# A change to a kernel

A Trainium2 kernel in raw Bass. Each change is traced through the code before it is run; then its result is given, and at the end why.

## The inputs

From the reference program:

~~~python
D_MODEL = 1024
BATCH = 1
SEQ = 256
DEPTH = 2
CHUNK = 64
D_HEAD = 64
QBLOCK = 128
ROPE_THETA = 10000.0
EPS = 1e-6
A_HEADS = 4
A_DV = 2 * D_HEAD
B_HEADS = 8
B_LOOKBACK = 8
B_BAND = (B_LOOKBACK + 1) * CHUNK
B_MAX_REL = 256
B_REL_SIZE = CHUNK + B_MAX_REL
C_HEADS = 4
C_DV = 2 * D_HEAD
N_BRANCH = 3
D_FF = 2816
A_QK = A_HEADS * 2 * D_HEAD
A_V = A_HEADS * A_DV
B_QKV = B_HEADS * D_HEAD
C_QK = C_HEADS * D_HEAD
C_V = C_HEADS * C_DV
SPLITS = (A_QK, A_QK, A_V, B_QKV, B_QKV, B_QKV, C_QK, C_QK, C_V, C_V, N_BRANCH * D_MODEL)
IN_COLS = sum(SPLITS)
DEPTH_2 = 1
GRID_W = 64
CTX_LEN = 256
D_MIX = D_MODEL
F_WIDTH = D_MIX // 4
N_FGROUPS = 4
FGROUP_DIM = F_WIDTH // N_FGROUPS
SSD_WIDTH = D_MIX - F_WIDTH
SSD_HEAD_DIM = 64
SSD_HEADS = SSD_WIDTH // SSD_HEAD_DIM
SSD_GROUPS = 4
HEADS_PER_GROUP = SSD_HEADS // SSD_GROUPS
D_STATE = 128
BC_WIDTH = SSD_GROUPS * D_STATE
CONV_DIM = SSD_WIDTH + 2 * BC_WIDTH
D_CONV = 7
CHUNK_2 = 128
XBC_OFF = F_WIDTH + SSD_WIDTH
def setup_inputs(seed=0):
    out = dict(first_inputs(seed))
    for name, value in second_inputs(seed + 1).items():
        if name != "x":
            out[name + "_2"] = value
    return out
def setup_inputs(seed=0):
    import zlib
    import numpy as np
    out = dict(_drawn_inputs(seed))
    spreads = {}
    factors = {'ffn1_norm': 3.332,
     'a_q_norm': 4.504,
     'a_k_norm': 4.52,
     'a_lambda_q1': 4.159,
     'a_subln': 4.328,
     'b_q_norm': 8.0,
     'b_k_norm': 8.0,
     'c_out_norm': 16.975,
     'ffn2_norm': 4.953,
     'b_ada_2': 13.679,
     'g_post_mix_2': 23.712,
     'g_post_ffn_2': 23.832,
     'conv_b_2': 46.529,
     'd_skip_2': 46.222,
     'g_ssd_2': 23.336,
     'a_lambda_q2': 3.685,
     'b_rel_bias': 3.731,
     'ctx_2': 8.0,
     'c_ctx_2': 7.156,
     'g_pre_mix_2': 7.481,
     'g_pre_ffn_2': 6.224,
     'a_log_2': 3.793}
    for name, (base, spread) in spreads.items():
        noise = np.random.default_rng([zlib.crc32(name.encode()), seed]).standard_normal(out[name].shape)
        drawn = base * np.exp(spread * noise) if base else spread * noise
        out[name] = __import__('jax').numpy.asarray(drawn.astype(out[name].dtype))
    for name, factor in factors.items():
        out[name] = (out[name] * factor).astype(out[name].dtype)
    return out
~~~

## The kernel

This version passes the check below. Parts that the changes do not touch are left out, as marked.

~~~python
import math
from contextlib import ExitStack
import numpy as np
import concourse.bass as bass
from concourse import mybir
F32 = mybir.dt.float32
F32R = mybir.dt.float32r
ALU = mybir.AluOpType
ACT = mybir.ActivationFunctionType
AX = mybir.AxisListType
P = 128
D = 1024
# ... lines 13 to 17 left out
FC = DFF // P
FI = FC // 2
# ... lines 20 to 23 left out
FFN_SLABS = 3 * FI
# ... lines 25 to 44 left out
def ada_of(f, i):
    return ADA_FFN * f + i - 2 if f < N_ADA // ADA_FFN and 2 <= i < 2 + ADA_FFN else None
ORDER = (("dt", 0), ("conv", 0), ("uz", 0), ("uz", 1), ("conv", 1), ("conv", 2), ("conv", 3), ("conv", 4), ("conv", 5),
# ... lines 48 to 50 left out
N_CTX = 6
# ... lines 52 to 54 left out
def weight_stream():
    after = {}
    for f in range(len(FFN_AT)):
        for i in range(1, FI):
            if ada_of(f, i) is not None:
                after[FFN_AT[f] + 3 * i - 1] = (True, ada_of(f, i))
            if ctx_of(f, i) is not None:
# ... lines 62 to 72 left out
def at_least(eng, sem, n):
    if n > 0:
        eng.wait_ge(sem, n)
def down_at(i):
    return 3 * i + 4 if i < FI - 1 else FFN_SLABS - 1
class Steps:
    def __init__(self, eng, sem):
        self.eng, self.sem, self.n = eng, sem, 0
    def done(self, ins):
        self.n += 1
        ins.then_inc(self.sem, 1)
        self.eng.wait_ge(self.sem, self.n)
PV = {}
_at = 0
for _name, _n in (("a_qk", 128), ("a_qk_swapped", 128), ("b_qk", 128), ("lambdas", 256),
                  ("subln", 128), ("c_out", 512), ("lam", 2)):
    PV[_name] = (_at, _at + _n)
    _at += _n
PVN = _at
PC = {}
_at = 0
for _name, _n in (("b_ada", 6 * KT), ("g_pre_mix", KT), ("g_post_mix", KT), ("g_pre_ffn", KT),
                  ("g_post_ffn", KT), ("conv_w", 14 * 7), ("conv_b", 14), ("d_skip", 6), ("g_ssd", 6),
                  ("dt_bias", 24), ("a_log", 24)):
    PC[_name] = (_at, _at + _n)
    _at += _n
PCN = _at
TAPS = 7
ROW = 64
NH = 12
NG = 4
XC = 6
NCONV = 14
AH, BH, CH = 4, 8, 4
LOWEST = -43.0
ACT_SET = "natural_log_exp_and_others"
NEG = -1.0e30
RB = 258
def build_program(nc, t):
    ctx = ExitStack()
    base = [1280]
    def at(name, shape, dtype, offset):
        return nc.alloc_sbuf_tensor_at(name, shape, dtype, offset=offset)
    def sb(name, shape, dtype=F32):
        size = 4 * int(np.prod(shape[1:]))
        base[0] += (size + 31) // 32 * 32
        return at(name, shape, dtype, base[0] - (size + 31) // 32 * 32)
    def operand_base():
        base[0] += (192 - base[0]) % 256
        return base[0]
    ring0 = base[0]
    assert ring0 % 256 == 0
    raw = sb("raw", [P, NS, SLAB])
    wlo = at("wlo", [P, NS, SLAB], F32R, ring0)
    whi = sb("whi", [P, NS, SLAB], F32R)
    xT = sb("xT", [P, KT, S])
    gains_all = sb("gains_all", [P, 3 * DEPTH * KT])
    hhi0 = operand_base()
    hhi = sb("hhi", [P, KT, S], F32R)
# ... lines 132 to 137 stand in the diff
    sel = sb("sel", [P, 32])
    mods_raw = sb("mods_raw", [P, 2 * N_ADA, 2])
    ada_turned = sb("ada_turned", [P, 64])
    f0 = base[0]
    base[0] += 8192
    t_gate = at("t_gate", [P, 512], F32, f0)
    t_up = at("t_up", [P, 512], F32, f0 + 2048)
    t_exp = at("t_exp", [P, 512], F32, f0 + 4096)
    t_hid = at("t_hid", [P, 512], F32, f0 + 6144)
    var = at("var", [P, RB], F32, f0 + 4096)
    rsq0 = at("rsq0", [P, RB], F32, f0 + 4096 + 1056)
    rsq1 = at("rsq1", [P, RB], F32, f0 + 4096 + 2112)
    score1 = at("score1", [P, 8, S], F32, f0)
    yc_sq = at("yc_sq", [P, 1024], F32, f0)
    merged = at("merged", [P, KT, S], F32, f0)
    rscale = sb("rscale", [P, RB])
    g0 = operand_base()
    gate_sig = sb("gate_sig", [P, 3 * KT, S])
    relbias = at("relbias", [P, BH, S], F32, g0 + 4 * 2 * KT * S)
    a0 = base[0]
    qkA = sb("qkA", [P, ST, 2, 512])
    ada_rows = at("ada_rows", [P, 256], F32, a0)
    gx = at("gx", [P, 2, 512], F32, a0)
    y_a = at("y_a", [P, ST, 512], F32, a0)
    y_c = at("y_c", [P, ST, 512], F32, a0 + 4096)
    b0 = base[0]
    qkB = sb("qkB", [P, ST, 2, 512])
    y_b = at("y_b", [P, ST, 512], F32, b0)
    c0 = base[0]
    qkC = sb("qkC", [P, ST, 2, 256])
    t0 = base[0]
    tmp = sb("tmp", [P, 2, 1024])
    score0 = at("score0", [P, 8, P], F32, t0 + 4096)
    sq = at("sq", [P, KT, S], F32, t0)
    for first in (hhi0, g0, a0, c0, t0, base[0]):
        assert first % 256 == 192, first
    hid_hi, hid_lo = ([at(f"hid_{part}{b}", [P, 2, S], F32R, at_b + 2048 * j) for b, at_b in enumerate((c0, base[0]))]
                      for j, part in enumerate(("hi", "lo")))
    qkT = sb("qkT", [P, 8, S])
    sqB = at("sqB", [P, 2, 1024], F32, base[0])
    pT = sb("pT", [P, 16, P])
    pTC = at("pTC", [P, CH, 2, S], F32, base[0] - 8192)
    yT_hi = at("yT_hi", [P, 12, S], F32R, t0)
    yT_lo = at("yT_lo", [P, 12, S], F32R, t0 + 12288)
    v0 = base[0]
    assert v0 % 256 == 192
    h1hi = sb("h1hi", [P, KT, S], F32R)
    h1lo = sb("h1lo", [P, KT, S], F32R)
    vA, vB, vC, gC = (at(name, [P, ST, 512], F32, hhi0 + 4096 * j) for j, name in enumerate(("vA", "vB", "vC", "gC")))
    m_hi = at("m_hi", [P, KT, S], F32R, hhi0)
    m_lo = at("m_lo", [P, KT, S], F32R, hhi0 + 8192)
    pv = sb("pv", [P, PVN])
    rope_cos = sb("rope_cos", [P, ST, HD])
    rope_sin = sb("rope_sin", [P, ST, HD])
    cosg = sb("cosg", [P, ST, 2, HD])
    sing = sb("sing", [P, ST, 2, HD])
    decay = sb("decay", [P, CH, S])
    small = sb("small", [P, 256])
    assert base[0] <= 229344, base[0]
    e0 = base[0]
# ... lines 198 to 201 left out
    assert base[0] <= 229344, base[0]
# ... lines 203 to 266 left out
    ps = ctx.enter_context(nc.psum_tensor("ps", [P, 8, 512], F32))
# ... lines 268 to 286 left out
    gate_scaled, gate_evac, sig_ready, hid_ready, hid_hi_ready, hid_lo_ready = (
        sem(n) for n in ("gate_scaled", "gate_evac", "sig_ready", "hid_ready", "hid_hi_ready", "hid_lo_ready"))
# ... lines 289 to 307 left out
    mods_evac, mods_summed, rows_evac = sem("mods_evac"), sem("mods_summed"), sem("rows_evac")
# ... lines 309 to 313 left out
    cdt_done, csums_done, h0_ready = (
        sem(n) for n in ("cdt_done", "csums_done", "h0_ready"))
# ... lines 316 to 386 left out
    def _(pool):
# ... lines 388 to 427 left out
        for j in range(N_CTX):
# ... lines 429 to 431 left out
            for h in range(2):
                c = 2 * j + h
                if 1 <= c <= 10:
                    cols = slice(h * S, (h + 1) * S)
                    dst = cxs_t[:, c - 1, :] if c <= XC else cb_t[:, c - 1 - XC, :]
                    ins = pool.tensor_tensor(dst, cpost[:, j % 2, cols], ccex[:, j % 2, cols], ALU.mult)
# ... lines 438 to 479 left out
    def _(act):
# ... lines 481 to 501 left out
        def ada_evacuate(a, bank):
            ada_used(act, a)
            at_least(act, mods_summed, a)
            act.activation(ada_rows[:, :], ps[:, bank, 0:256], ACT.Copy).then_inc(rows_evac, 1)
# ... lines 506 to 515 left out
        def ffn(g0, f):
            def gate_sigmoid(i):
                act.wait_ge(gate_scaled, f * FI + i + 1)
                sigmoid(t_exp[:, :]).then_inc(sig_ready, 1)
            def hidden_hi(i):
                act.wait_ge(hid_ready, f * FI + i + 1)
# ... lines 522 to 526 left out
            def ctx_conv(i):
                bank = 6 - 2 * (i % 2)
                if ctx_of(f, i + 1) is not None:
                    cut_hi(CTX0 + ctx_of(f, i + 1))
                j = ctx_of(f, i)
                if j is not None:
                    cols = slice(0, S if j == N_CTX - 1 else 2 * S)
                    slab_used(act, CTX0 + j)
                    at_least(act, cconv_low, j - 1)
                    if j == 2:
                        act.wait_ge(cdt_done, 1)
                    act.activation(cpre[:, j % 2, cols], ps[:, bank, cols], ACT.Copy).then_inc(cpre_evac, 1)
# ... lines 539 to 548 left out
                if i == 8:
                    act.wait_ge(csums_done, 1)
                    act.activation(tail_c, ps[:, bank, 0:48], ACT.Exp).then_inc(tail_ready, 1)
            def ctx_tokens(i):
                bank = 6 - 2 * (i % 2)
# ... lines 554 to 557 left out
                for h in range(2):
                    c = 2 * j + h
                    if 1 <= c <= 10:
                        q = c - 1 if c <= XC else c - 1 - XC
                        dst = (cxs_tok if c <= XC else cb_tok)[:, :, q * P:(q + 1) * P]
                        ins = act.activation(dst, ps[:, bank, h * S:(h + 1) * S].rearrange("p (t n) -> p t n", n=P), ACT.Copy)
# ... lines 564 to 574 left out
            for i in range(1, FI):
                if ada_of(f, i) is not None:
                    ada_evacuate(ada_of(f, i), 6 - 2 * (i % 2))
# ... lines 578 to 589 left out
                if i < FI - 1:
# ... lines 591 to 593 left out
        act.dma_start(ones[:, :], t["ones"]).then_inc(ones_landed, 16)
# ... lines 595 to 832 left out
            if c == 19:
                conv_sigmoid(NCONV - 1)
                z_sigmoid(0)
        cut_hi(b2 + WOUT20 + 3)
        z_sigmoid(1)
        z_sigmoid(2)
        slab_used(act, b2 + WOUT20 - 1)
        act.activation(hhi[:, 0:2, :], u_t[:, :, :], ACT.Copy).then_inc(ycat_hi_ready, 1)
        for j in range(XC // 2):
            act.wait_ge(y_gated, j + 1)
            act.activation(sq[:, 2 * j:2 * j + 2, :], z_t[:, 2 * j:2 * j + 2, :], ACT.Square).then_inc(sq2_ready, 1)
        rsqrt2(1)
        for j in range(1, 4):
            act.wait_ge(y_normed, j)
            act.activation(hhi[:, 2 * j:2 * j + 2, :], z_t[:, 2 * j - 2:2 * j, :], ACT.Copy).then_inc(ycat_hi_ready, 1)
        cut_hi(b2 + WOUT20 + 4)
        cut_hi(b2 + WOUT20 + 5)
        for j in range(4):
            slab_used(act, b2 + WOUT20 + j)
            act.activation(sq[:, 2 * j:2 * j + 2, :], ps[:, 4 + j, :], ACT.Square).then_inc(sq2_ready, 1)
        rsqrt2(2)
        cut_hi(b2 + FFN30 + 2)
        for j in range(4):
            act.wait_ge(x_mixed, 1 + j)
            act.activation(sq[:, 2 * j:2 * j + 2, :], xT[:, 2 * j:2 * j + 2, :], ACT.Square).then_inc(sq2_ready, 1)
        rsqrt2(3)
        for j in range(4):
            act.wait_ge(gx_ready, j + 1)
            act.activation(hhi[:, 2 * j:2 * j + 2, :], gx[:, j % 2, :], ACT.Copy).then_inc(h_hi_ready, 1)
        cut_hi(b2 + FFN30 + 3)
        ffn(b2 + FFN30, 2 * DEPTH)
        for j in range(4):
            if j < 3:
                act.wait_ge(acc_done, 3 * 2 * DEPTH + j + 1)
            else:
                slab_used(act, b2 + FFN30 + FFN_SLABS - 1)
            act.activation(sq[:, 2 * j:2 * j + 2, :], ps[:, j, :], ACT.Square).then_inc(sq2_ready, 1)
        rsqrt2(4)
    @block.tensor
    def _(pe):
        def weights(g):
            slot = PLACE[g] % NS
            pe.wait_ge(lo_done[slot], SPLITS[g])
            return slot
        def ada(a, bank):
            slot = ADA_PLACE[a] % NS
            pe.wait_ge(landed[slot], 16 * (ADA_PLACE[a] // NS + 1))
            if a == 0:
                pe.wait_ge(c_ready, 1)
            for j in range(2):
                for kk in range(4):
                    k = 4 * j + kk
                    ins = pe.matmul(ps[32 * kk:32 * kk + 32, bank, 0:256], c_pad[:, k, :], raw[:, slot, k * 256:(k + 1) * 256],
                                    start=(j == 0), stop=(j == 1), tile_position=(0, 32 * kk))
            ins.then_inc(used[slot], 1)
        def ada_sum(a, bank):
            pe.wait_ge(rows_evac, a + 1)
            cols = ada_rows[:, :].rearrange("p (m s n) -> p m s n", m=2, s=4)
            for q in range(4):
# ... lines 892 to 897 stand in the diff
            w_hi, w_lo = (w[:, slot, b * P:(b + 1) * P] for w in (whi, wlo))
            pe.matmul(out, w_hi, hi, start=start, stop=False, skip_group_check=skip)
            pe.matmul(out, w_lo, hi, start=False, stop=False, skip_group_check=skip)
            return pe.matmul(out, w_hi, lo, start=False, stop=stop, skip_group_check=skip)
        def token_sums(n, token_major):
            bank = 6 if token_major else 7
            if n == 0:
                pe.wait_ge(ones_landed, 16)
            pe.wait_ge(sq_added, n + 1)
            for k in range(2):
                ins = pe.matmul(ps[:, bank, 0:S], ones[:, :], sq[:, k, :], start=(k == 0), stop=(k == 1))
            if token_major:
                for tt in range(ST):
                    for k in range(2):
                        ins = pe.matmul(ps[:, bank, S + tt:S + tt + 1], sq[:, k, tt * P:(tt + 1) * P],
                                        ones[:, 0:1], start=(k == 0), stop=(k == 1))
            ins.then_inc(ssum_done, 1)
        def ffn(g0, f, n, h_hi, h_lo):
            def chunk(g, bank):
                slot = weights(g)
                for c in range(2):
                    for k in range(KT):
                        ins = block3(ps[:, bank, c * S:(c + 1) * S], slot, c * KT + k, h_hi[:, k, :],
                                     h_lo[:, k, :], start=(k == 0), stop=(k == KT - 1))
                ins.then_inc(used[slot], 1)
            def down(i):
                slot = weights(g0 + down_at(i))
                pe.wait_ge(hid_lo_ready, f * FI + i + 1)
                hi, lo = hid_hi[i % 2], hid_lo[i % 2]
                for k in range(2):
                    for m in range(KT):
                        ins = block3(ps[:, m // 2, (m % 2) * S:(m % 2 + 1) * S], slot, k * KT + m,
                                     hi[:, k, :], lo[:, k, :],
                                     start=(i == 0 and k == 0 and m % 2 == 0), stop=False, skip=True)
                ins.then_inc(used[slot], 1)
            def ctx_first(i):
                bank = 6 - 2 * (i % 2)
                j = ctx_of(f, i)
                if j is not None:
                    if j == 0:
                        pe.wait_ge(hc_lo_ready, 4)
                    slot = weights(CTX0 + j)
                    for c in range(1 if j == N_CTX - 1 else 2):
                        for k in range(KT):
                            ins = block3(ps[:, bank, c * S:(c + 1) * S], slot, c * KT + k, hhi[:, k, :], hlo[:, k, :],
                                         start=(k == 0), stop=(k == KT - 1))
                    ins.then_inc(used[slot], 1)
                if i == 8:
                    pe.wait_ge(dA_ready, 1)
                    pe.wait_ge(tables_landed, 16 * 3)
                    f_, b_ = slice(0, 12), slice(12, 24)
                    sums = (((GT, dAc[0][:, f_]), (ones[:, :], dAc[1][:, f_])), ((LT, dAc[0][:, b_]),),
                            ((GT, dAc[1][:, f_]),), ((LT, dAc[1][:, b_]), (ones[:, :], dAc[0][:, b_])))
                    for q, terms in enumerate(sums):
                        for t_, (lhs, rhs) in enumerate(terms):
                            ins = pe.matmul(ps[:, bank, 12 * q:12 * q + 12], lhs, rhs, start=(t_ == 0), stop=(t_ == len(terms) - 1))
                    ins.then_inc(csums_done, 1)
            def ctx_second(i):
                bank = 6 - 2 * (i % 2)
                if i == 3:
                    pe.wait_ge(cpre_evac, 2)
                    for tt in range(ST):
# ... lines 960 to 965 stand in the diff
                    if i == 8:
                        pe.wait_ge(tail_ready, 1)
                    pe.wait_ge(cconv_silu, j + 1)
                    for h in range(2):
                        c = 2 * j + h
                        if 1 <= c <= 10:
                            src = cxs_t[:, c - 1, :] if c <= XC else cb_t[:, c - 1 - XC, :]
                            for tt in range(ST):
                                ins = pe.transpose(ps[:, bank, h * S + tt * P:h * S + (tt + 1) * P],
                                                   src[:, tt * P:(tt + 1) * P], ident[:, :])
                    ins.then_inc(ctok_done, 1)
            def ctx_evacuated(i):
                if ctx_of(f, i) is not None:
                    pe.wait_ge(cpre_evac, i - 1)
                if i == 3:
                    pe.wait_ge(dt_abs, 1)
                if 5 <= i < 5 + N_CTX:
                    pe.wait_ge(ctok_ready, i - 4)
            at_least(pe, gate_evac, f * FI)
            at_least(pe, hid_ready, f * FI)
            for j in range(4):
                pe.wait_ge(h_lo_ready, 4 * n + j + 1)
                for half in range(2):
                    slot = weights(g0 + half) if j == 0 else PLACE[g0 + half] % NS
                    for c in range(2):
                        for k in (2 * j, 2 * j + 1):
                            ins = block3(ps[:, 4 + half, c * S:(c + 1) * S], slot, c * KT + k, h_hi[:, k, :], h_lo[:, k, :],
                                         start=(c == 0 and k == 0), stop=(k == KT - 1), skip=True)
                    if j == 3:
                        ins.then_inc(used[slot], 1)
            if f == 2:
                pe.wait_ge(csq_ready, 1)
                for k in range(2):
                    ins = pe.matmul(ps[:, 7, S:2 * S], ones[:, :], csq[:, k, :], start=(k == 0), stop=(k == 1))
# ... lines 1000 to 1017 stand in the diff
                if i >= 2:
                    pe.wait_ge(hid_ready, f * FI + i - 1)
                elif n < NF3:
                    pe.wait_ge(var_ready, n + 1)
# ... lines 1022 to 1029 stand in the diff
            slot = weights(g0 + down_at(FI - 1))
            pe.wait_ge(hid_lo_ready, f * FI + FI)
            hi, lo = hid_hi[(FI - 1) % 2], hid_lo[(FI - 1) % 2]
            for m in range(KT):
                for k in range(2):
                    ins = block3(ps[:, m // 2, (m % 2) * S:(m % 2 + 1) * S], slot, k * KT + m,
                                 hi[:, k, :], lo[:, k, :], start=False, stop=(k == 1), skip=True)
                if m % 2 == 1 and m < KT - 1:
                    ins.then_inc(acc_done, 1)
            ins.then_inc(used[slot], 1)
        for l in range(DEPTH):
            m = l * LAYER_SLABS
            n = 3 * l
            ffn(m, 2 * l, n, h1hi, h1lo)
            def group(g):
                if g >= 2:
                    pe.wait_ge(proj_evac, NGRP * l + g - 1)
                for half in range(2):
                    slot = weights(m + PROJ0 + 2 * g + half)
                    for kk in range(4):
                        k = 4 * half + kk
                        if g == 0 and kk % 2 == 0:
                            pe.wait_ge(h_lo_ready, 4 * (n + 1) + k // 2 + 1)
                        w_hi, w_lo = (w[:, slot, kk * 512:(kk + 1) * 512] for w in (whi, wlo))
                        for tt in range(ST):
                            out = ps[:, 2 * (g % 2) + tt, :]
                            h_hi, h_lo = (h[:, k, tt * P:(tt + 1) * P] for h in (h1hi, h1lo))
                            pe.matmul(out, h_hi, w_hi, start=(k == 0), stop=False)
                            pe.matmul(out, h_hi, w_lo, start=False, stop=False)
                            ins = pe.matmul(out, h_lo, w_hi, start=False, stop=(k == KT - 1))
                    ins.then_inc(used[slot], 1)
                if g == 0:
                    token_sums(n + 1, True)
            def stage(k):
                at_least(pe, att_free, l * NATT + k)
            def transposes(k, tiles):
                for j, tile in enumerate(tiles):
                    ins = pe.transpose(ps_flat[:, 2048 + j * P:2048 + (j + 1) * P], tile, ident[:, :])
                ins.then_inc(att_full, 1)
            def scores(k, width):
                tt = 1 if width == S else 0
                for j in range(4):
                    for par in range(2):
                        rows = slice(64 * par, 64 * par + 64)
                        c = 2048 + (4 * par + j) * width
# ... lines 1075 to 1087 stand in the diff
                                     h1lo[:, kk, :], start=(kk == 0), stop=(kk == KT - 1))
                ins.then_inc(used[slot], 1)
            def q_and_k(qk, heads_per_tile_cols):
                return [qk[:, tt, part, c * P:(c + 1) * P] for part in range(2)
                        for c in range(heads_per_tile_cols) for tt in range(ST)]
            def values(h):
                cols = slice(h * P, (h + 1) * P)
                pe.matmul(ps[:, 5, cols], pT[:, 3 * h, :], vA[:, 0, cols], start=True, stop=False)
                pe.matmul(ps[:, 5, cols], pT[:, 3 * h + 1, :], vA[:, 1, cols], start=False, stop=True)
                return pe.matmul(ps[:, 4, cols], pT[:, 3 * h + 2, :], vA[:, 0, cols], start=True, stop=True)
            def b_head(p):
                h = 2 * (p % 4) + p // 4
                return slice(h * HD, (h + 1) * HD)
            for g in range(5):
                group(g)
            if l == 0:
                pe.wait_ge(const_landed, 64)
            stage(TA)
            pe.wait_ge(qk_ready, 3 * l + 1)
            transposes(TA, q_and_k(qkA, 4))
            group(5)
            stage(SA1)
            scores(SA1, S)
            group(6)
            stage(SA0)
            scores(SA0, P)
            group(7)
            stage(TB)
            pe.wait_ge(qk_ready, 3 * l + 2)
            transposes(TB, q_and_k(qkB, 4))
            group(8)
            stage(WA)
            pe.wait_ge(w_ready, l + 1)
            transposes(WA, [src for h in range(AH)
                            for src in (score1[:, h, 0:P], score1[:, h, P:S], score0[:, h, :])])
            gate_slab(0)
            stage(PVA)
            for h in range(AH):
                ins = values(h)
            ins.then_inc(att_full, 1)
            stage(SB1)
            scores(SB1, S)
            gate_slab(1)
            stage(SB0)
            scores(SB0, P)
            gate_slab(2)
# ... lines 1134 to 1140 stand in the diff
            transposes(WB1, [score1[:, p, kt * P:(kt + 1) * P] for p in range(8) for kt in range(2)])
            gate_slab(5)
            stage(PVB1)
            for p in range(8):
                for kt in range(2):
                    ins = pe.matmul(ps[:, 4, b_head(p)], pT[:, 2 * p + kt, :], vB[:, kt, b_head(p)],
                                    start=(kt == 0), stop=(kt == 1))
            ins.then_inc(att_full, 1)
            stage(WB0)
            pe.wait_ge(exps_ready, 4 * l + 4)
            transposes(WB0, [score0[:, p, :] for p in range(8)])
            gate_slab(6)
            stage(PVB0)
            for p in range(8):
                ins = pe.matmul(ps[:, 4, b_head(p)], pT[:, p, :], vB[:, 0, b_head(p)], start=True, stop=True)
            ins.then_inc(att_full, 1)
            gate_slab(7)
            stage(SC)
            for j in range(2):
                for par in range(2):
                    rows = slice(64 * par, 64 * par + 64)
                    for kt in range(2):
                        width = S - kt * P
                        ins = pe.matmul(ps[:, 4 + 2 * par + kt, j * width:(j + 1) * width],
                                        qkT[rows, 2 + j, kt * P:(kt + 1) * P],
                                        qkT[rows, j, kt * P:S], start=True, stop=True)
            ins.then_inc(att_full, 1)
            gate_slab(8)
            stage(PVC)
            for h in range(CH):
                cols = slice(h * P, (h + 1) * P)
                pe.matmul(ps[:, 4, cols], pTC[:, h, 0, 0:P], vC[:, 0, cols], start=True, stop=True)
                for kt in range(2):
                    ins = pe.matmul(ps[:, 5, cols], pTC[:, h, kt, P:S], vC[:, kt, cols],
                                    start=(kt == 0), stop=(kt == 1))
            ins.then_inc(att_full, 1)
            gate_slab(9)
# ... lines 1178 to 1184 stand in the diff
            for q in range(6):
                if q == 3:
                    pe.wait_ge(y_ready, 3 * l + 3)
                    transposes(TYC, [y_c[:, tt, c * P:(c + 1) * P] for c in range(4) for tt in range(ST)])
                if q == 4:
                    stage(NATT)
# ... lines 1191 to 1196 stand in the diff
                        kk = 4 * (q // 2) + k
                        ins = block3(ps_flat[:, c:c + S], slot, mm * 4 + k, yT_hi[:, kk, :], yT_lo[:, kk, :],
                                     start=(k == 0), stop=(k == 3))
                ins.then_inc(used[slot], 1)
            def wout(q, half):
                slot = weights(m + WOUT0 + q) if half == 0 else PLACE[m + WOUT0 + q] % NS
                pe.wait_ge(m_lo_ready, 2 * l + half + 1)
                for c in range(2):
                    for k in range(4 * half, 4 * half + 4):
                        ins = block3(ps[:, q, c * S:(c + 1) * S], slot, c * KT + k, m_hi[:, k, :],
                                     m_lo[:, k, :], start=(c == 0 and k == 0), stop=(k == KT - 1), skip=True)
                if half == 1:
                    ins.then_inc(used[slot], 1)
            wout(0, 0)
            wout(1, 0)
            wout(0, 1)
            wout(1, 1)
            wout(2, 0)
            wout(2, 1)
            wout(3, 0)
            wout(3, 1)
            ffn(m + FFN20, 2 * l + 1, n + 2, h1hi, h1lo)
        def sums2(k, count, bank, src, waits):
            for j in range(count):
                if j % 2 == 0:
                    pe.wait_ge(sq2_ready, waits[j // 2])
                ins = pe.matmul(ps[:, bank, 0:S], ones[:, :], src[:, j, :], start=(j == 0), stop=(j == count - 1))
            ins.then_inc(sum2_done, 1)
        b2 = BLOCK2_0
        pe.wait_ge(x_ready, 4 * NF3 - 3)
        sums2(0, KT, 0, sq[:, :, :], [1, 2, 3, 4])
        def state(d, g, bank, pairs):
            for j, (lhs, rhs) in enumerate(pairs):
                ins = pe.matmul(ps[:, bank + 2 * d + g // 2, (g % 2) * S:(g % 2) * S + 192], lhs[:, g * P:(g + 1) * P],
                                rhs[:, g * 192:(g + 1) * 192], start=(j == 0), stop=(j == len(pairs) - 1))
            return ins
        pe.wait_ge(hid_ready, 2 * DEPTH * FI)
        pe.wait_ge(ctok_ready, N_CTX)
        pe.wait_ge(xw_ready, 1)
        for d in range(2):
            for g in range(NG):
                ins = state(d, g, 4, [(cb_tok[:, i, :], xw_c[i][:, d, :]) for i in range(2)])
        ins.then_inc(states_done, 1)
        def projected(c, ins):
            if c % 2 == 0 and c < 22:
                ins.then_inc(proj2_done, 1)
            else:
                ins.then_inc(used[PLACE[b2 + c // 2] % NS], 1)
        for j in range(4):
            pe.wait_ge(hx_lo_ready, j + 1)
            if j == 0:
                pe.wait_ge(var2_ready, 1)
                pe.wait_ge(x_ready, 4 * NF3)
            for c in range(4):
                slot = weights(b2 + c // 2) if j == 0 else PLACE[b2 + c // 2] % NS
                for k in (2 * j, 2 * j + 1):
                    ins = block3(ps[:, c, 0:S], slot, (c % 2) * KT + k, hhi[:, k, :], hlo[:, k, :],
                                 start=(k == 0), stop=(k == KT - 1))
                if j == 3:
                    projected(c, ins)
        def projection(c):
            slot = weights(b2 + c // 2)
            before, j = ORDER[c - 4]
            pe.wait_ge({"dt": dtT_ready, "conv": conv_ready, "uz": uz_evac}[before], j + 1)
# ... lines 1261 to 1286 left out
        for c in range(4, 23):
# ... lines 1288 to 1293 left out
            if c == 8:
                pe.wait_ge(dA_ready, 2)
                f_, b_ = slice(0, 12), slice(12, 24)
                sums = ((GT, dAx[0][:, f_]), (LT, dAx[1][:, b_]), (ones[:, :], dAx[0][:, f_]), (ones[:, :], dAx[1][:, b_]),
# ... lines 1298 to 1397 left out
    def _(dve):
# ... lines 1399 to 1413 left out
        def token_scale(n, width):
            bank = 6 if width == RB else 7
            dve.wait_ge(ssum_done, n + 1)
            dve.tensor_scalar(var[:, 0:width], ps[:, bank, 0:width], 1.0 / D, EPS, ALU.mult, ALU.add)\
# ... lines 1418 to 1421 left out
        def mods_out(a, bank):
            dve.wait_ge(mods_summed, a + 1)
            done(dve.transpose(ada_turned[:, :], ps[:, bank, 256:320]))
            dve.tensor_copy(mods_raw[:, 2 * a:2 * a + 2, :],
                            ada_turned[:, :].rearrange("p (m n) -> p m n", m=2)[:, :, 0:2]).then_inc(mods_evac, 1)
# ... lines 1427 to 1454 left out
        def modulation(first, last):
            m = slice(first, last)
            dve.wait_ge(ctx_landed, 32)
            dve.wait_ge(mods_evac, last // 2)
# ... lines 1459 to 1470 left out
            done(dve.tensor_scalar(dt_[v], dabs[v], 0.0, None, ALU.is_equal))
            tt_(dabs[v], dabs[v], dt_[v], ALU.add)
            done(tt_(dln[v], dln[v], dt_[v], ALU.add))
            done(dve.reciprocal(dabs[v], dabs[v]))
            done(tt_(dln[v], dln[v], du[v], ALU.mult))
            done(tt_(dln[v], dln[v], dabs[v], ALU.mult))
            done(dve.scalar_tensor_tensor(dt_[v], dv[v], 0.0, dln[v], ALU.max, ALU.add))
            dve.wait_ge(a_exp, 1)
            t24 = "p (t n) -> p t n"
            dve.scalar_tensor_tensor(dA[v].rearrange(t24, n=24), dt_[v].rearrange(t24, n=24), -1.0,
                                     aexp.unsqueeze(1).to_broadcast([P, 2, 24]), ALU.mult, ALU.mult).then_inc(dA_ready, 1)
        def ctx_conv(j, h):
            c = 2 * j + h
            if 1 <= c <= 10:
                q = c - 1
                cols = slice(h * S, (h + 1) * S)
                dve.wait_ge(cpre_evac, j + 1)
                at_least(dve, cconv_silu, j - 1)
                src, dst = cpre[:, j % 2, cols], cpost[:, j % 2, cols]
                done(dve.tensor_scalar(dst, src, conv_w[:, q, mid:mid + 1], conv_b[:, q:q + 1], ALU.mult, ALU.add))
                for d in (-3, -2, -1, 1, 2, 3):
                    lo, hi = max(0, -d), S - max(0, d)
                    done(dve.scalar_tensor_tensor(dst[:, lo:hi], src[:, lo + d:hi + d], conv_w[:, q, mid + d:mid + d + 1],
                                                  dst[:, lo:hi], ALU.mult, ALU.add))
                ins = dve.tensor_scalar(ccex[:, j % 2, cols], dst, LOWEST, None, ALU.max)
                if h == 1 or c == 10:
                    ins.then_inc(cconv_low, 1)
        def ffn(g0, f):
            r2b = rscale[:, 0:S].unsqueeze(1).to_broadcast([P, 2, S])
            pair = "p (a b) -> p a b"
            def gate(i):
                bank = 4 + 2 * (i % 2)
                slab_used(dve, g0 + 3 * i - 1 if i else g0)
                tt_(t_gate[:, :].rearrange(pair, a=2), ps[:, bank, :].rearrange(pair, a=2), r2b, ALU.mult)\
                    .then_inc(gate_evac, 1)
                dve.wait_ge(gate_evac, f * FI + i + 1)
                dve.tensor_scalar(t_exp[:, :], t_gate[:, :], LOWEST, None, ALU.max).then_inc(gate_scaled, 1)
                done(tt_(t_up[:, :].rearrange(pair, a=2), t_gate[:, :].rearrange(pair, a=2), r2b, ALU.mult))
            def up(i):
                bank = 5 + 2 * (i % 2)
                dve.wait_ge(sig_ready, f * FI + i + 1)
                done(tt_(t_up[:, :], t_up[:, :], t_exp[:, :], ALU.mult))
                slab_used(dve, g0 + 3 * i if i else g0 + 1)
                tt_(t_hid[:, :], ps[:, bank, :], t_up[:, :], ALU.mult).then_inc(hid_ready, 1)
            def hidden_lo(i):
                dve.wait_ge(hid_hi_ready, f * FI + i + 1)
                tt_(hid_lo[i % 2][:, :, :].rearrange("p a b -> p (a b)"), t_hid[:, :],
                    hid_hi[i % 2][:, :, :].rearrange("p a b -> p (a b)").bitcast(F32),
                    ALU.subtract).then_inc(hid_lo_ready, 1)
            gate(0)
            up(0)
            cut_lo(g0 + 4)
            hidden_lo(0)
            for i in range(1, FI):
                gate(i)
                cut_lo(g0 + 3 * i + 2)
                if f == 3 and 0 <= i - 3 < N_CTX:
                    ctx_conv(i - 3, 0)
                up(i)
# ... lines 1530 to 1537 stand in the diff
                else:
                    hidden_lo(i)
                    cut_lo(g0 + 3 * i + 3)
                if f == 3 and 0 <= i - 3 < N_CTX:
                    ctx_conv(i - 3, 1)
                cut_lo(g0 + 3 * i + 4)
                if f == 2 and i == 2:
                    modulation(0, 2 * KT)
                    done(dve.tensor_scalar(amix[:, :, :], mods[:, KT:2 * KT, :], 1.0, None, ALU.add))
                    done(tt_(amix[:, :, :], amix[:, :, :], vec2("g_pre_mix").unsqueeze(2).to_broadcast([P, KT, 2]), ALU.mult))
                    dve.wait_ge(crsq_ready, 1)
                    newton(cvar[:, :], crsq[:, :], cstep[:, :], crs[:, :]).then_inc(crs_ready, 1)
                if f == 2 and i == 4:
                    dve.wait_ge(cnorm_ready, 1)
                    for k in range(KT):
                        ins = dve.tensor_scalar(ctxT[:, k, :], ctxT[:, k, :], amix[:, k, 1:2], mods[:, k, 1:2], ALU.mult, ALU.add)
                    ins.then_inc(cmod_ready, 1)
                if f == 3 and i == 4:
                    dt_plus(0)
                if f == 3 and i == 5:
                    dt_final(0)
                if f == 3 and i == 8:
                    dve.wait_ge(tail_ready, 1)
                    tt_(wc, tail_c, dt_[0], ALU.mult).then_inc(wx_ready, 1)
                if f == 3 and i == 9:
                    dve.wait_ge(tables_landed, 16 * 3)
                    dve.tensor_copy(ident_r[:, :], ident[:, :])
                    dve.tensor_scalar(mask_r[:, :, :], tri[:, 2:4, :], -2.0 ** 100, None, ALU.mult).then_inc(masks_ready, 1)
                    modulation(2 * KT, 6 * KT)
                    done(dve.tensor_scalar(affn, mods[:, 4 * KT:5 * KT, 0], 1.0, None, ALU.add))
                    tt_(affn, affn, vec2("g_pre_ffn"), ALU.mult)
                    tt_(gmix, mods[:, 2 * KT:3 * KT, 0], vec2("g_post_mix"), ALU.mult)
                    done(tt_(gffn, mods[:, 5 * KT:6 * KT, 0], vec2("g_post_ffn"), ALU.mult))
        dve.wait_ge(cvec_landed, 16)
        dve.tensor_scalar(csilu[:, :], cvec[:, :], LOWEST, None, ALU.max).then_inc(c_low, 1)
        for j in range(4):
            low(0, j)
        cut_lo(0)
        cut_lo(1)
        for l in range(DEPTH):
            m = l * LAYER_SLABS
            n = 3 * l
            if l > 0:
                split(n, add_ffn(m - FFN_SLABS, 2 * l - 1))
            cut_lo(m + 2)
            cut_lo(m + 3)
            token_scale(n, S)
            if l == 1:
                dve.wait_ge(csum_done, 1)
                dve.tensor_scalar(cvar[:, :], ps[:, 7, S:2 * S], 1.0 / D, EPS, ALU.mult, ALU.add).then_inc(cvar_ready, 1)
            if l == 0:
                dve.wait_ge(c_sig, 1)
                done(dve.memset(c_pad[:, :, :], 0.0))
                tt_(c_pad[:, :, 0:2], csilu[:, :].rearrange("p (k v) -> p k v", v=2),
                    cvec[:, :].rearrange("p (k v) -> p k v", v=2), ALU.mult)
                dve.wait_ge(const_landed, 64)
                done(tt_(sel[:, :], ident[:, 0:32], ident[:, 32:64], ALU.add))
                done(tt_(sel[:, :], sel[:, :], ident[:, 64:96], ALU.add))
                tt_(sel[:, :], sel[:, :], ident[:, 96:128], ALU.add).then_inc(c_ready, 1)
# ... lines 1597 to 1671 left out
            def score_max(k, stage, score, keys, bias):
                dve.wait_ge(att_full, l * NATT + stage + 1)
                src = ps_flat[:, 2048:2048 + 8 * keys].rearrange("p (m n) -> p m n", m=8)
                if bias is None:
# ... lines 1676 to 1844 left out
        def norm2_start(k, bank, channels):
            dve.wait_ge(sum2_done, k + 1)
            dve.tensor_scalar(var2[:, :], ps[:, bank, 0:S], 1.0 / channels, EPS, ALU.mult, ALU.add).then_inc(var2_ready, 1)
# ... lines 1848 to 1850 left out
        def norm2(k, bank, channels):
            norm2_start(k, bank, channels)
# ... lines 1853 to 2005 left out
def ffn_stream(gate, up, down):
# ... lines 2007 to 2009 left out
    for i in range(1, FI):
        out += [g[i], u[i], d[i - 1]]
    out.append(d[FI - 1])
# ... lines 2013 to 2043 left out
def lay_out(a):
# ... lines 2045 to 2095 left out
    out["ones"] = np.ones((P, P), f)
# ... lines 2097 to 2110 left out
~~~

## The check

Each version is built for the chip and then run in the instruction-level simulator with its race detector on. The run must end, and the outputs must be finite and agree with the reference within bounds. A version can fail by a data race, a semaphore race, a deadlock, NaN or inf, wrong values, a read of memory that it has not written, or a refusal by the build. The simulator fills memory that was never written with NaN and refuses most reads of bytes that still belong to an earlier tile.

## Change 1, to the kernel above

~~~diff
--- before.py
+++ after.py
@@ -132,6 +132,7 @@
     hlo = sb("hlo", [P, KT, S], F32R)
     ident = sb("ident", [P, P])
     ones = sb("ones", [P, P])
+    fixed = at("fixed", [P, 256], F32, base[0] - 1024)
     cvec = sb("cvec", [P, 2 * KT])
     csilu = sb("csilu", [P, 2 * KT])
     c_pad = sb("c_pad", [P, KT, 32])
@@ -892,6 +893,11 @@
                 ins = pe.matmul(ps[32 * q:32 * q + 32, bank, 256:320].rearrange("p (m n) -> p m n", m=2), sel[:, :],
                                 cols[:, :, q, :], start=True, stop=True, tile_position=(0, 32 * q))
             ins.then_inc(mods_summed, 1)
+        def settle(bank):
+            cols = fixed[:, :].rearrange("p (m s n) -> p m s n", m=2, s=4)
+            for q in range(4):
+                pe.matmul(ps[32 * q:32 * q + 32, bank, 256:320].rearrange("p (m n) -> p m n", m=2), sel[:, :],
+                          cols[:, :, q, :], start=True, stop=True, tile_position=(0, 32 * q))
         LE, GE, GT, LT = (tri[:, j, :] for j in range(4))
         dAc, dAx = ([dA[v][:, 24 * i:24 * i + 24] for i in range(2)] for v in range(2))
         def block3(out, slot, b, hi, lo, start, stop, skip=False):
@@ -960,6 +966,7 @@
                         ins = pe.transpose(ps[:, bank, 24 * tt:24 * tt + 24], cpre[0:24, 0, tt * P:(tt + 1) * P],
                                            ident[0:24, 0:24])
                     ins.then_inc(cdt_done, 1)
+                    settle(bank)
                 j = i - 5
                 if 0 <= j < N_CTX:
                     pe.wait_ge(cpre_evac, min(i - 1, N_CTX))
@@ -1000,18 +1007,25 @@
                 ins.then_inc(csum_done, 1)
             if n < NF3:
                 token_sums(n, False)
+            if f > 0:
+                settle(6)
             for i in range(1, FI):
                 if i >= 2:
                     pe.wait_ge(gate_evac, f * FI + i - 1)
                     if ada_of(f, i - 1) is not None:
-                        pe.wait_ge(mods_evac, ada_of(f, i - 1) + 1)
+                        pe.wait_ge(rows_evac, ada_of(f, i - 1) + 1)
+                    if ada_of(f, i - 2) is not None:
+                        pe.wait_ge(mods_evac, ada_of(f, i - 2) + 1)
                     if f == 3:
                         ctx_evacuated(i - 1)
                 chunk(g0 + 3 * i - 1, 4 + 2 * (i % 2))
-                a = ada_of(f, i)
+                a, before = ada_of(f, i), ada_of(f, i - 1)
+                if a is not None or before is not None:
+                    pe.wait_ge(gate_evac, f * FI + i)
                 if a is not None:
-                    pe.wait_ge(gate_evac, f * FI + i)
                     ada(a, 6 - 2 * (i % 2))
+                if before is not None:
+                    ada_sum(before, 6 - 2 * (i % 2))
                 if f == 3:
                     pe.wait_ge(gate_evac, f * FI + i)
                     ctx_first(i)
@@ -1022,8 +1036,6 @@
                     if f == 2:
                         pe.wait_ge(cvar_ready, 1)
                 chunk(g0 + 3 * i, 5 + 2 * (i % 2))
-                if a is not None:
-                    ada_sum(a, 6 - 2 * (i % 2))
                 if f == 3:
                     ctx_second(i)
                 down(i - 1)
@@ -1075,13 +1087,15 @@
                         ins = pe.matmul(ps_flat[:, c:c + width], qkT[rows, j, tt * P:(tt + 1) * P],
                                         qkT[rows, 4 + j, 0:width], start=True, stop=True)
                 ins.then_inc(att_full, 1)
-            def gate_slab(k):
+            def gate_slab(k, settled=False):
                 bank = (k + 2) % 4
                 if k < 4:
                     pe.wait_ge(proj_evac, NGRP * l + (8 if k < 2 else 9))
                 else:
                     pe.wait_ge(gsig_scaled, NGATE * l + k - 3)
                 slot = weights(m + GATE0 + k)
+                if settled:
+                    settle(bank)
                 for c in range(2):
                     for kk in range(KT):
                         ins = block3(ps[:, bank, c * S:(c + 1) * S], slot, c * KT + kk, h1hi[:, kk, :],
@@ -1134,7 +1148,7 @@
             stage(TC)
             pe.wait_ge(qk_ready, 3 * l + 3)
             transposes(TC, q_and_k(qkC, 2))
-            gate_slab(3)
+            gate_slab(3, True)
             gate_slab(4)
             stage(WB1)
             pe.wait_ge(exps_ready, 4 * l + 3)
@@ -1178,7 +1192,7 @@
             stage(TYAB)
             pe.wait_ge(y_ready, 3 * l + 2)
             transposes(TYAB, [y[:, tt, c * P:(c + 1) * P] for y in (y_a, y_b) for c in range(4) for tt in range(ST)])
-            gate_slab(10)
+            gate_slab(10, True)
             gate_slab(11)
             stage(TYC)
             pe.wait_ge(gsig_scaled, NGATE * l + NGATE)
@@ -1191,6 +1205,8 @@
                 if q >= 2:
                     pe.wait_ge(br_evac, 6 * l + q - 1)
                 slot = weights(m + BR0 + q)
+                if q == 3:
+                    settle(2)
                 for mm in range(4):
                     c = (q % 2) * 1024 + mm * S
                     for k in range(4):
@@ -1530,8 +1546,8 @@
                 if f == 3 and i == 3:
                     dve.wait_ge(cdt_done, 1)
                     dt_value(0, ps[:, 4, 0:48])
-                if ada_of(f, i) is not None:
-                    mods_out(ada_of(f, i), 6 - 2 * (i % 2))
+                if ada_of(f, i - 1) is not None:
+                    mods_out(ada_of(f, i - 1), 6 - 2 * (i % 2))
                 if i < FI - 1:
                     cut_lo(g0 + 3 * i + 3)
                     hidden_lo(i)
~~~

### Trace

1. Hunks in the diff's order.
   - Alias `fixed`, [P, 256] F32, at `base[0] - 1024`.
   - New `settle(bank)`: four PE matmuls into `ps[32q:32q+32, bank, 256:320]` from `sel` and `fixed`.
   - `settle(bank)` after `cdt_done` in `ctx_second(3)`.
   - `settle(6)` in each ffn with f > 0. `ada_sum` moves one trip later, with changed `rows_evac`, `mods_evac` and `gate_evac` waits.
   - `gate_slab` gains a `settled` flag, used at k = 3 and k = 10.
   - `settle(2)` at branch slab q = 3.
   - DVE `mods_out` moves one trip later.

2. What does `fixed` cover? `ident` and `ones` are each 128 * 4 = 512 bytes, adjacent, with sizes that are multiples of 32. `base[0] - 1024` is the start of `ident`, so `fixed` is `ident` followed by `ones`. No space is added. The rearrangement is 2 * 4 * 32 = 256 columns. Each `cols[:, :, q, :]` is 2 x 32 = 64 elements, matching 256:320. Operands and tile positions have the form of `ada_sum`, with outputs at partitions 32q and column tile 32q.

3. Are those bytes written before the first settle? The first on PE is `gate_slab(3, True)` in layer 0. `const_landed, 64` is waited on after `group(4)`, before `stage(TA)`. `ones_landed, 16` is waited on in `token_sums(0, ...)`. `sel` is finished by the DVE op that raises `c_ready`, and `ada(0)` in ffn 0 does `pe.wait_ge(c_ready, 1)`. All three waits precede it on PE.

4. The moved `ada_sum`. `modulation(2 * KT, 6 * KT)` needs `mods_evac` at 24, while ffn 3 uses these banks for ctx. The sizes fit 8 slabs in each of f = 0, 1, 2, at i = 2..9; the constant's own line is left out. Taking that:
   - i = 2: `ada(0)` goes to bank 6 after `gate_evac >= 2`. `before` is None.
   - ACT does `at_least(act, mods_summed, 0)`, no wait, fills `ada_rows` and raises `rows_evac` to 1.
   - i = 3: PE waits `rows_evac >= 1`, then chunk writes bank 6. `ada(1)` goes to bank 4 and `ada_sum(0)` to bank 4 columns 256:320, reading `ada_rows`.

5. Does ACT overwrite `ada_rows`, or read bank 4, while `ada_sum(0)` runs? ACT's evacuation of a = 1 waits for `mods_summed >= 1`, raised by the last matmul of `ada_sum(0)`. PE matmuls complete in program order, so both the buffer and the bank are guarded.

6. Is bank 4 free at i = 4? PE waits `rows_evac >= 2` and `mods_evac >= 1` before chunk(4) into bank 4. These cover ACT's read of 0:256 and DVE's read of 256:320.
   Last trip, i = 10: it waits for a = 7's rows and a = 6's mods before chunk into bank 4. Then `ada_sum(7)` writes bank 6, after `gate_evac >= 10` has covered gate(9).

7. Could it deadlock? DVE at i waits for `mods_summed` of slab i-1 after gate(i) and up(i). PE issues that sum at trip i after `gate_evac` i, which is gate(i-1). The up chunk of trip i waits `hid_ready` i-1, which is up(i-2). At the next ffn, ACT's evacuation of a = 8 needs `mods_summed >= 8`, reached at i = 10. No cycle appears in the printed waits.

8. ACT reads 0:256 and DVE reads 256:320 of one bank, both released by `mods_summed`. Read against read collides too, by the Trainium skill's PSUM page. DVE's `mods_out` follows `up(i)`, which waits `sig_ready` i+1. ACT runs `ada_evacuate` at the top of trip i. Whether `gate_sigmoid(i)` follows it on ACT is in left-out lines, so this place gives no verdict.

9. `settle(6)` in f = 2 or 3: could `mods_out` of the previous ffn's i = 10 still be reading bank 6? PE no longer waits for that `mods_evac`. It does wait for `h_lo_ready` of the new norm before the first chunks. DVE produces the low half after `mods_out`, whose transpose is closed by `done(...)`. In f = 1, `stage(NATT)` has released the attention banks. `token_sums(n, False)` uses bank 7, not 6. These hold. For f = 4 the users of bank 6 in block 2 are largely left out.

10. `gate_slab(3, True)`: bank (3+2) % 4 = 1, after the `proj_evac` wait. `gate_slab(10, True)`: bank 0, after `gsig_scaled` 7, covering slab 6 in the same bank. `settle(2)` at q = 3 follows `br_evac >= 2`, so q = 1's banks 2 and 3 are out. Each real group then overwrites columns 256:320 under its own `start`. No value is damaged.

11. `settle(bank)` in `ctx_second(3)`, f = 3. The bank is 6 - 2 * 1 = 4. PE waits `cpre_evac, 2`, transposes dt into `ps[:, 4, 0:24]` and `24:48`, and the last transpose does `ins.then_inc(cdt_done, 1)`. The next four PE instructions are settle's, writing `ps[32q:32q+32, 4, 256:320]` over all four quadrants.

12. Who is released by `cdt_done`? For bank 4, DVE: `dve.wait_ge(cdt_done, 1)` then `dt_value(0, ps[:, 4, 0:48])`. It reads bank 4 in all partitions. Is anything holding settle until that read is over? PE's wait for it is `pe.wait_ge(dt_abs, 1)` in `ctx_evacuated(3)`, run at i = 4, after settle. Before the change the next writer of bank 4 was chunk(4), behind that wait; `down(2)` in between writes banks 0 to 3.

13. Is DVE held until settle ends? The increment sits on the transpose before settle, and settle increments nothing. DVE's earlier steps gate(3) and up(3) wait only on PE work before `ctx_second`. So write and read are unordered either way.

14. Do disjoint columns save it? The PSUM page says no: a TensorE write and a VectorE read in one bank and quadrant collide even at different columns, and the guard must be by bank. The bytes read stay finite and unmodified by settle, so the failure is the conflict rather than the numbers.

15. Weighing. The moved sums, the alias and the other settles close on printed waits, apart from the omitted lines named. The `ctx_second(3)` settle puts a PE write of bank 4 beside DVE's dt read of bank 4 with no semaphore between them, on every schedule unordered. The expected first failure is a PSUM bank conflict there. The remaining doubt is a detector that compares bytes only.

Verdict before the run: it fails with a data race (chance of passing: 20 in 100).

### Result

The version read memory that it had not written, or went out of bounds.

~~~text
RuntimeError: Attempt to read data for sbuf tensor fixed_58 (id: 15) accessed memory that's potentially conflicting with
  - ident_56 (line 115, 
~~~

## Trying a fix

The message, cut after its first entry, says that a read through `fixed_58` (id 15) touched bytes conflicting with `ident_56`; line 115 is given for `ident_56`. `fixed = at("fixed", [P, 256], F32, base[0] - 1024)` lies over `ident` and `ones`, 512 bytes each. Both are filled under their own names; nothing writes `fixed`, so `settle` reads bytes that still belong to other tensors. The waits cannot cure that. A repair must read 64 filled columns through their owner. `ones` serves because `sums2` still uses it in block 2. No other printed line uses `fixed`. Separately, steps 11 to 13 hold: `settle(bank)` after `cdt_done` writes bank 4 beside DVE's read; it belongs before the transposes, after the `cpre_evac` wait.

~~~diff
--- before.py
+++ after.py
@@ -133,5 +133,4 @@
     ident = sb("ident", [P, P])
     ones = sb("ones", [P, P])
-    fixed = at("fixed", [P, 256], F32, base[0] - 1024)
     cvec = sb("cvec", [P, 2 * KT])
     csilu = sb("csilu", [P, 2 * KT])
@@ -895,8 +894,8 @@
             ins.then_inc(mods_summed, 1)
         def settle(bank):
-            cols = fixed[:, :].rearrange("p (m s n) -> p m s n", m=2, s=4)
+            cols = ones[:, :].rearrange("p (m s n) -> p m s n", m=2, s=2)
             for q in range(4):
                 pe.matmul(ps[32 * q:32 * q + 32, bank, 256:320].rearrange("p (m n) -> p m n", m=2), sel[:, :],
-                          cols[:, :, q, :], start=True, stop=True, tile_position=(0, 32 * q))
+                          cols[:, :, q % 2, :], start=True, stop=True, tile_position=(0, 32 * q))
         LE, GE, GT, LT = (tri[:, j, :] for j in range(4))
         dAc, dAx = ([dA[v][:, 24 * i:24 * i + 24] for i in range(2)] for v in range(2))
@@ -963,9 +962,9 @@
                 if i == 3:
                     pe.wait_ge(cpre_evac, 2)
+                    settle(bank)
                     for tt in range(ST):
                         ins = pe.transpose(ps[:, bank, 24 * tt:24 * tt + 24], cpre[0:24, 0, tt * P:(tt + 1) * P],
                                            ident[0:24, 0:24])
                     ins.then_inc(cdt_done, 1)
-                    settle(bank)
                 j = i - 5
                 if 0 <= j < N_CTX:
~~~

`ones` is written under its own name and PE has waited for `ones_landed`, so the refused read is gone; each matmul still streams 64 columns. In `ctx_second(3)` the settle now follows ACT's second copy and precedes the transpose that releases DVE. No count changes. The remaining risk lies in left-out lines: `sel` may be overlaid in block 2 before the settle of f = 4, and readers of bank 6 there are partly unseen. Passing is likelier than not. Chance of passing: 77 in 100.

The patched version passed the check.

The pass confirms that reading `ones` under its own name removes the refusal. All three hunks ran together, so the moved settle is not proven alone and no run showed the bank 4 conflict; the patched version was not run on a chip. By the code the patch cures both. It gives up the `ident` operand columns and the settle's place beside DVE's dt read. The doubt about `sel` in block 2 was a guess at left-out lines.

## Why change 1 failed

The deciding rule comes from the check's description and the message: most reads, under a new name, of bytes that still belong to another tensor are refused, `settle`'s matmul reads of `fixed` among them. Before the change each constant was read by PE in the printed lines only as `ident` or `ones`, the names under which it was loaded, so no alias was in play.

On a chip this alias alone does no harm: by the code both constants are at those addresses, and PE has passed `const_landed, 64` and `ones_landed, 16` before that call. Only the checker objects. A chip run is not run.

The trace in hindsight. Step 3 went wrong. It asked "Are those bytes written before the first settle?" and closed on arrival waits, without asking under which name they were written. Step 15 then closed "the alias" with it, and ranked the bank 4 overlap first, although the refused read is met on every schedule.

The bank 4 finding of steps 11 to 14 follows from the PSUM page. No run shows it, since the reported stop came first. The patched version does not have it: settle now precedes the transposes, and `cdt_done` on the last of them is raised after settle's matmuls, since PE completes matmuls in order.

To carry over. When a change adds a second tensor name over existing SBUF bytes, look for a write under that name before its first read; waits proving that the bytes arrived under the old names do not satisfy this checker.
